# A change to a kernel

A Trainium2 kernel in raw Bass. Each change is traced through the code before it is run; then its result is given, and at the end why.

## The inputs

From the reference program:

~~~python
D_MODEL = 1024
BATCH = 1
SEQ = 512
DEPTH = 2
MEM_LEN = 256
EPS = 1e-6
NEG_INF = -1e30
FORCE_SCORE = 1e4
POOL_WIDTH = D_MODEL // 2
POOL_WINDOWS = (2, 4, 8, 16)
POOL_GROUPS = len(POOL_WINDOWS)
POOL_GROUP_DIM = POOL_WIDTH // POOL_GROUPS
DN_WIDTH = D_MODEL - POOL_WIDTH
DN_HEAD_DIM = 128
DN_HEADS = DN_WIDTH // DN_HEAD_DIM
DN_CONV = 4
DN_CHUNK = 64
A_SIZES = (POOL_WIDTH, DN_WIDTH, DN_WIDTH, DN_WIDTH, DN_WIDTH, DN_HEADS, DN_HEADS)
IN_A_COLS = POOL_WIDTH + 4 * DN_WIDTH + 2 * DN_HEADS
NSA_HEAD_DIM = 64
NSA_HEADS = D_MODEL // NSA_HEAD_DIM
NSA_GROUPS = 4
NSA_REP = NSA_HEADS // NSA_GROUPS
NSA_KV = NSA_GROUPS * NSA_HEAD_DIM
CMP_LEN = 32
CMP_STRIDE = 16
CMP_HIDDEN = 2 * NSA_HEAD_DIM
SLC_LEN = 64
SLC_TOP = 16
WINDOW = 512
NSA_QBLOCK = 32
C_SIZES = (D_MODEL, NSA_KV, NSA_KV, NSA_KV, NSA_KV, NSA_KV, NSA_KV, 3 * NSA_HEADS)
IN_C_COLS = D_MODEL + 6 * NSA_KV + 3 * NSA_HEADS
XA_HEADS = 4
XA_HEAD_DIM = D_MODEL // XA_HEADS
FF_DIM = 4 * D_MODEL
def setup_inputs(seed=0):
    out = dict(first_inputs(seed))
    for name, value in second_inputs(seed + 1).items():
        if name != "x":
            out[name + "_2"] = value
    return out
def setup_inputs(seed=0):
    import zlib
    import numpy as np
    out = dict(_drawn_inputs(seed))
    spreads = {}
    factors = {'c_pe_k': 8.0,
     'xa_ln': 8.0,
     'xa_mem_ln': 4.777,
     'a_q_gain_2': 8.0,
     'a_k_gain_2': 8.0,
     'a_sinks_2': 8.0,
     'b_conv_b_2': 8.0,
     'c_gamma_2': 8.0}
    for name, (base, spread) in spreads.items():
        noise = np.random.default_rng([zlib.crc32(name.encode()), seed]).standard_normal(out[name].shape)
        drawn = base * np.exp(spread * noise) if base else spread * noise
        out[name] = jnp.asarray(drawn.astype(out[name].dtype))
    for name, factor in factors.items():
        out[name] = (out[name] * factor).astype(out[name].dtype)
    return out
~~~

## The kernel

This version passes the check below. Parts that the changes do not touch are left out, as marked.

~~~python
from contextlib import ExitStack
import concourse.bass as bass
from concourse import mybir
F32 = mybir.dt.float32
U32 = mybir.dt.uint32
ALU = mybir.AluOpType
ACT = mybir.ActivationFunctionType
AX = mybir.AxisListType
P = 128
D = 1024
KB = D // P
T1 = 512
META = 16
T2 = T1 + META
# ... lines 15 to 69 left out
NORM = {}
def _norm(name, per, groups):
    global _b, _g
    before = list(NORM.values())[-1]["group0"] if NORM else 0
    NORM[name] = dict(per=per, groups=groups, block0=_b, group0=_g, index=len(NORM), before=before)
    _b += per * groups
    _g += groups
_norm("a", 8, 1)
_norm("dn_qk", 1, 8)
_norm("dn_o", 1, 4)
for _l in range(2):
    if _l:
        _norm("c", 8, 1)
    _norm(f"mem{_l}", 8, 1)
    _norm(f"xa{_l}", 8, 1)
    _norm(f"ff{_l}", 8, 1)
# ... lines 86 to 92 stand in the diff
PREPARED_IN = {"a": None, "mem0": "a_out", "xa0": "xv0", "ff0": "xo0", "c": "f20", "mem1": "c_out", "xa1": "xv1", "ff1": "xo1",
               "A0": "f21", "B": "A0_out", "C": "B_out", "A1": "C_out"}
# ... lines 95 to 101 left out
def normed(name):
    return NORM[name]["group0"] + NORM[name]["groups"]
def rooted(name):
    return NORM[name]["index"] + 1
# ... lines 106 to 112 left out
def build(nc, x_dram, mem_in, meta_in, w_tiles, w_narrow, w_cmp, consts, pick_halves, params, out, stop=None):
    ctx = ExitStack()
    with ctx:
        def sb(name, shape, dt=F32):
            return ctx.enter_context(nc.sbuf_tensor(name, shape, dt))
        def sem(name):
            return ctx.enter_context(nc.semaphore(name))
# ... lines 120 to 123 left out
        AUX = sb("AUX", [P, 20 * T2])
        SCR = sb("SCR", [P, 12 * T2])
# ... lines 126 to 129 left out
        PL = ctx.enter_context(nc.psum_tensor("PL", [P, 4, 512], F32))
        PX = ctx.enter_context(nc.psum_tensor("PX", [P, 4, 512], F32))
        def K(name, a=0, b=None):
            at, w = CONST_AT[name]
            return cst[:, at + a:at + (w if b is None else b)]
# ... lines 135 to 137 left out
        def blocks(buf, T, at=0, n=None):
# ... lines 139 to 143 left out
        S2 = blocks(SCR, T2, 0, 12)
        res1 = resid[:, :, META:T2]
        ident = K("ident")
        sq_buf, std_buf = S2[:, 4:8], S2[:, 8:10]
# ... lines 148 to 161 left out
        norm_sq = sem("norm_sq")
        norm_sq_used = sem("norm_sq_used")
        norm_std = sem("norm_std")
# ... lines 165 to 167 left out
        norm_done = sem("norm_done")
# ... lines 169 to 200 left out
        wa_s, wa_max, wa_exp, wa_nrm, wa_tps, wa_pt, wa_o, wa_oc, wa_out = (
            sem(n) for n in ("wa_s", "wa_max", "wa_exp", "wa_nrm", "wa_tps", "wa_pt", "wa_o", "wa_oc", "wa_out"))
        wa_sink, wa_upper = sem("wa_sink"), sem("wa_upper")
# ... lines 204 to 210 stand in the diff
            sem(n) for n in ("hg_mul", "hg_ps", "hg_att", "hg_reg", "hg_act", "hg_z"))
        hg_kt, hg_ktsb, hg_o, hg_osb, hg_ds, hg_st = (
# ... lines 213 to 215 left out
        rows_out, max_in = sem("rows_out"), sem("max_in")
# ... lines 217 to 222 left out
        STEPS_BY = {n: sum(list(per.values())[:i + 1]) for i, n in enumerate(per)}
        SLOPE = [2.0 ** (-8.0 * (h + 1) / 16) for h in range(16)]
        N_S, N_BANK = 4, 3
# ... lines 226 to 230 left out
        def half(h):
            return slice(64 * (h % 2), 64 * (h % 2) + 64)
# ... lines 233 to 365 left out
        def memory_jobs():
            jobs = []
            for h in range(4):
                for i in range(4):
                    q = slice(P * i, P * i + P)
                    jobs.append(dict(nq=P, nk=MEM, scale=1.0 / 16, group=h * 4 + i, first=True, last=True,
                                     scores=[(Z1[:, 2 * h + e, q], xk[:, 2 * h + e, :]) for e in range(2)],
# ... lines 373 to 383 left out
        SWAPS = [(Z2[:, 8:10, :], S2[:, 4:6, :]), (Z2[:, 0:4, :], Z2[:, 12:16, :]), (Z2[:, 4:8, :], Z2[:, 16:20, :])]
        def swapped(b):
            return S2[:, b - 4, :] if b >= 8 else Z2[:, 12 + b, :]
# ... lines 387 to 389 left out
        def w_pair(kind, m):
            return 2 * ([n for n, k in enumerate(W_USES) if k == kind][m] % 2)
        N_W = 4 * NT2
        N_WS = 4
        wS = [SCR[:, 1040 * j:1040 * (j + 1)].rearrange("p (h k) -> p h k", h=4) for j in range(N_WS)]
        wPT = [SCR[:, 4160 + 1024 * j:4160 + 1024 * (j + 1)].rearrange("p (c n) -> p c n", c=2) for j in range(2)]
        w_nm, w_sm, w_rc = ([tiny[:, 16 * j + 4 * x:16 * j + 4 * x + 4] for j in range(N_WS)] for x in range(3))
# ... lines 397 to 402 stand in the diff
        STAGES = [("mem0", memory_jobs()), ("mem1", memory_jobs())]
        JOBS, job0, group0 = {}, {}, {}
# ... lines 405 to 445 left out
        vt_b = AUX[:, 0:5 * 2048].rearrange("p (j n) -> p j n", j=5)
        Doff = [0, 528, 928, 1200, 1344]
# ... lines 448 to 455 stand in the diff
        ML_PIECES = sorted(((j, c, a, e) for j in range(NT2) for c, a, e in pieces(P * j)), key=lambda t: (t[1], t[0]))
        NP = len(ML_PIECES)
# ... lines 458 to 468 left out
        def og_block(u):
            return Z2[:, 16 + u, :]
# ... lines 471 to 491 left out
        HG_LEVELS = [(2 * p + e, v) for p in range(4) for v in range(NV) for e in range(2)]
# ... lines 493 to 629 left out
        def _(pe):
# ... lines 631 to 637 left out
            def norm(name, ready=()):
                src, dst, gain, inv, T = norm_spec(name)
                N = NORM[name]
                G = N["groups"]
# ... lines 642 to 656 left out
                if G == 1:
                    rows, lhs = P, lambda b: K("ones")
                if G > 1:
                    rows, lhs, pick = G, lambda b: K("sum_row", 7 - b // N["per"], 7 - b // N["per"] + G), K("pick")
# ... lines 661 to 677 left out
            def linear(name, ready, source=None, prepared=None):
# ... lines 679 to 684 left out
                def block_ready(k):
                    if prepared and k < 7:
                        pe.wait_ge(xn_block, xn_blocks_before(prepared) + k + 1)
                    elif prepared:
                        pe.wait_ge(norm_done, normed(prepared))
# ... lines 690 to 727 left out
            def unit(name, u, prepared=None):
# ... lines 729 to 732 left out
                for k in range(KB):
                    if prepared:
                        pe.wait_ge(*((xn_block, xn_blocks_before(prepared) + k + 1) if k < 7
                                     else (norm_done, normed(prepared))))
# ... lines 737 to 740 left out
            def row_sums(name, b):
                N = NORM[name]
                G, at, bb = N["groups"], 2 * (N["index"] % 2), N["block0"] + b
                pe.wait_ge(norm_sq, bb + 1)
# ... lines 745 to 758 stand in the diff
                G = N["groups"]
                if g == 0:
                    pe.wait_ge(norm_rows, rooted(name))
                if g >= 2:
                    pe.wait_ge(norm_done, N["group0"] + g - 1)
                for c, a, e in halves(norm_spec(name)[-1]):
                    mm = pe.matmul(PX[:, 2 * (g % 2) + c, 0:e - a], K("pick", P * g, P * g + P)[0:G, :],
                                   std_buf[0:G, N["index"] % 2, a:e], start=True, stop=True)
                mm.then_inc(norm_bc, 1)
            def attention(name):
                jobs, J0, G0 = JOBS[name], job0[name], group0[name]
                pe.wait_ge(t_sb, nt[0])
                def scores(n):
                    job, J = jobs[n], J0 + n
                    if J >= N_BANK:
                        pe.wait_ge(sc_exp, J - N_BANK + 1)
                    for e, (q, k) in enumerate(job["scores"]):
                        mm = pe.matmul(sc_bank[J % N_BANK][0:job["nq"], 0:job["nk"]], q, k, start=e == 0,
                                       stop=e == len(job["scores"]) - 1)
                    mm.then_inc(sc_ps, 1)
                def turn(n):
                    job, J = jobs[n], J0 + n
                    pe.wait_ge(sc_nrm, J + 1)
                    if J >= N_BANK:
                        pe.wait_ge(pt_sb, J - N_BANK + 1)
                    nq = job["nq"]
                    for c, (k0, kn, _) in enumerate(job["chunks"]):
                        mm = pe.transpose(pt_bank[J % N_BANK][0:kn, P * c:P * c + nq], Sbuf[J % N_S][0:nq, k0:k0 + kn],
                                          ident[0:nq, 0:nq])
                    mm.then_inc(pt_ps, 1)
                def values(n):
                    job, J = jobs[n], J0 + n
                    G = G0 + job["group"]
# ... lines 792 to 811 left out
            def delta():
# ... lines 813 to 824 left out
                def turned(i):
                    blk, c = (8, 4)[i // 4], i % 4
                    if i >= 2:
                        pe.wait_ge(kv_sb, i - 1)
                    for h in range(H4):
                        mm = pe.transpose(PX[:, 1 + 2 * (i % 2), P * h:P * h + P], A1[:, blk + h, P * c:P * c + P], ident)
                    mm.then_inc(kv_ps, 1)
# ... lines 832 to 1032 left out
            def nsa():
# ... lines 1034 to 1109 left out
                def scores(unit):
# ... lines 1111 to 1126 left out
                def turn(n):
# ... lines 1128 to 1139 left out
                def values(unit):
# ... lines 1141 to 1171 left out
            def window(i):
# ... lines 1173 to 1175 left out
                def gate_part(u, k0, k1):
# ... lines 1177 to 1218 left out
                gate_part(2, 0, KB)
                pe.wait_ge(pick_in, 16 * (i + 1))
                for x in range(2):
                    pe.wait_ge(*((wq_v, 2 * i + 2) if x == 0 else (wq_rs, i + 1)))
                    at = w_pair("kb", x)
                    for c, a, e in halves(T2):
# ... lines 1225 to 1241 stand in the diff
                def turn(m):
                    nq, k0, k1 = w_span(m // 4)
                    if m:
                        pe.wait_ge(wa_pt, N_W * i + m)
                    for h in range(4):
                        if h % 2 == 0:
# ... lines 1248 to 1254 stand in the diff
                    q_tile, g = m // 4, m % 4
                    nq, k0, k1 = w_span(q_tile)
                    pe.wait_ge(wa_pt, N_W * i + m + 1)
                    if m >= 2:
                        pe.wait_ge(wa_oc, N_W * i + m - 1)
                    for c, a in enumerate(range(k0, k1, P)):
# ... lines 1261 to 1267 stand in the diff
                pe.wait_ge(wq_kd, 2 * i + 2)
                pe.wait_ge(wq_kn, 2 * i + 2)
                for x in range(2):
# ... lines 1271 to 1283 stand in the diff
                quadrants(n + "_out", [(wa_out, N_W * (i + 1))])
            def mlstm():
# ... lines 1286 to 1342 left out
                def values(s):
# ... lines 1344 to 1356 left out
                def totals(h, c):
                    n, first = 2 * h + c, 0 if c else P
                    pe.wait_ge(ml_keys, n + 1)
                    if n:
                        pe.wait_ge(ml_den, n)
                    if c == 0:
                        pe.matmul(PX[:, 3, 0:P], K("ones"), Dbuf[h % 2][:, 0:P], start=True, stop=True)
                    pe.matmul(PX[:, 3, first:HALF], K("ones"), key_sum[:, c * HALF + first:(c + 1) * HALF],
                              start=True, stop=True).then_inc(ml_total, 1)
                pe.wait_ge(vt_sb, 20)
                products(0)
                for s in range(ML_STEPS):
# ... lines 1369 to 1372 left out
                    values(s)
# ... lines 1374 to 1377 left out
                totals(7, 1)
                pe.wait_ge(ml_sb, 16)
# ... lines 1380 to 1390 stand in the diff
                    j, q = CV_STEPS[n]
                    w = min(P, T2 - P * j)
# ... lines 1393 to 1411 left out
                def level(h, v):
                    m = HG_LEVELS.index((h, v))
                    if m >= 2:
                        before = HG_LEVELS[m - 2]
                        pe.wait_ge(*((hg_att, HG_FILLS.index(before) + 1) if before in HG_FILLS
# ... lines 1417 to 1509 left out
        def _(act):
# ... lines 1511 to 1547 left out
            def joined_squares(b):
# ... lines 1549 to 1554 left out
                for x in range(2):
# ... lines 1556 to 1559 left out
                    act.activation(sq, res1[:, b, :], ACT.Square,
                                   scale=Q("final_ln", b, b + 1) if x else 1.0).then_inc(norm_sq, 1)
# ... lines 1562 to 1565 left out
            def norm_root(name):
# ... lines 1567 to 1570 left out
                rows = P if N["groups"] == 1 else N["groups"]
                act.activation(pair(std_buf[0:rows, N["index"] % 2, 0:T], T), psb(PX[0:rows], 2 * (N["index"] % 2), T),
                               ACT.Sqrt, scale=inv, bias=(K("eps", 2, 3) if name == "A0" else K("eps", 0, 1))[0:rows]
                               ).then_inc(norm_std, 1)
# ... lines 1575 to 1607 left out
            def square(name, b):
                bb = NORM[name]["block0"] + b
                if bb >= 4:
                    act.wait_ge(norm_sq_used, bb - 3)
                act.activation(sq_buf[:, bb % 4, 0:norm_spec(name)[-1]], norm_spec(name)[0][b], ACT.Square).then_inc(norm_sq, 1)
            def root(name):
                N, T = NORM[name], norm_spec(name)[-1]
                G = N["groups"]
                act.wait_ge(norm_sq_used, N["block0"] + N["per"] * G)
                act.wait_ge(norm_done, N["before"])
                act.activation(pair(std_buf[0:G, N["index"] % 2, 0:T], T), psb(PX[0:G], 2 * (N["index"] % 2), T),
                               ACT.Sqrt, scale=norm_spec(name)[3], bias=K("eps", 0, 1)[0:G]).then_inc(norm_std, 1)
            def attention(name):
                jobs, J0 = JOBS[name], job0[name]
                def exps(n):
                    job, J = jobs[n], J0 + n
                    nq, b = job["nq"], J % N_S
                    act.wait_ge(sc_max, J + 1)
                    src, scale = sc_bank[J % N_BANK], job["scale"]
                    if J >= N_S:
                        act.wait_ge(pt_ps, J - N_S + 1)
                    act.activation(Sbuf[b][0:nq, 0:job["nk"]], src[0:nq, 0:job["nk"]], ACT.Exp, scale=scale,
                                   bias=nm[b][0:nq], accum_out=sm[b][0:nq]).then_inc(sc_exp, 1)
                def turned(n):
# ... lines 1632 to 1650 left out
            def delta(ready):
# ... lines 1652 to 1693 left out
                def turned(i):
                    c = i % 4
                    act.wait_ge(kv_ps, i + 1)
                    if i % 4 == 0:
                        act.wait_ge(norm_done, NORM["dn_qk"]["group0"] + (4 if i == 0 else 8))
                    for h in range(H4):
                        ins = act.activation((vtm, ktm)[i // 4][:, c, h, :], PX[:, 1 + 2 * (i % 2), P * h:P * h + P], ACT.Copy,
                                             scale=(beC, kdC)[i // 4][:, c, h:h + 1])
                    ins.then_inc(kv_sb, 1)
# ... lines 1703 to 1735 left out
            def nsa(ready):
# ... lines 1737 to 1788 left out
                def exps(n):
                    S = nsa_rows(n)
                    act.wait_ge(na_max, n + 1)
                    if NSA[n][0] == "cmp":
                        act.activation(S, S, ACT.Exp, scale=0.125).then_inc(na_exp, 1)
                        return
                    S, j = S[:, 0:P * (NSA[n][2] + 1)], NSA_JOB[n] % N_JS
                    act.activation(S, S, ACT.Exp, scale=-1.0, bias=job_nm[:, j:j + 1], accum_out=job_sm[:, j:j + 1]).then_inc(na_exp, 1)
                def turned(n):
                    act.wait_ge(na_tps, n + 1)
                    if NSA[n][0] == "cmp":
# ... lines 1800 to 1802 left out
                        act.activation(cPT[pr % 2], nsa_bank(n)[0:64, :], ACT.Copy).then_inc(na_pt, 1)
# ... lines 1804 to 1807 left out
                    act.activation(PTpair[m % N_PT][:, 0:w], nsa_bank(n)[:, 0:w], ACT.Copy).then_inc(na_pt, 1)
# ... lines 1809 to 1817 left out
            def window(i, ready):
                n = f"A{i}"
                norm(n, ready)
                for g in range(6):
# ... lines 1822 to 1824 left out
                    for b in ((2 * g - 2, 2 * g - 1) if g else ()):
                        act.wait_ge(psum_free, LIN[n + "_in"]["unit0"] + 3 + b)
                        act.activation(qk_sq[b], Z2[:, b, :], ACT.Square).then_inc(wq_sq, 1)
                act.wait_ge(wq_sum, i + 1)
                act.activation(pair(qk_rows, T2), psb(PX[0:74], w_pair("sum", 0), T2), ACT.Sqrt, scale=1.0 / 64,
                               bias=K("eps", 0, 1)[0:74]).then_inc(wq_root, 1)
                for j, (rows, turned_rows) in enumerate(SWAPS):
                    for q in range(4):
                        to = 32 * (q + 1 - 2 * (q % 2))
                        act.dma_start(turned_rows[to:to + 32], rows[32 * q:32 * q + 32]).then_inc(act_in[j], 16)
# ... lines 1835 to 1843 left out
                act.activation(vdup[0:META, 4, :, 0:64], src, ACT.Copy).then_inc(wq_v, 1)
                def open_gate(u):
                    act.wait_ge(psum_free, LIN[n + "_z"]["unit0"] + 3 + u)
                    act.activation(zgate[:, u, :], zgate[:, u, :], ACT.Silu).then_inc(wq_z, 1)
                open_gate(0)
                act.wait_ge(wq_tps, i + 1)
                at = w_pair("rs", 0)
                for x in range(2):
                    for nq, t0, t1 in ((P, 0, 4), (META, 4, 5)):
                        rows = PX[0:nq, at, 74 * t0:74 * t1].rearrange("p (i r) -> p i r", r=74)[:, :, 64 * x:64 * x + 8]
                        ins = act.activation(w_rs[0:nq, t0:t1, 0:16].rearrange("p i (g x e) -> p i g x e", g=4, x=2)[:, :, :, x, :],
# ... lines 1855 to 1869 stand in the diff
                    act.wait_ge(wa_sink, N_W * i + m + 1)
                    act.wait_ge(wa_max, N_W * i + m + 1)
                    for h in range(4):
                        S = wS[j][0:nq, h, 0:k1 - k0 + 1]
                        ins = act.activation(S, S, ACT.Exp, scale=-1.0, bias=w_nm[j][0:nq, h:h + 1],
                                             accum_out=w_sm[j][0:nq, h:h + 1])
                    ins.then_inc(wa_exp, 1)
                def turned(m):
                    nq, k0, k1 = w_span(m // 4)
                    act.wait_ge(wa_tps, N_W * i + m + 1)
                    if m >= 2:
# ... lines 1881 to 1894 stand in the diff
            def mlstm(ready):
                norm("B", ready)
                quadrants("B_in")
                def values_turned(n):
# ... lines 1899 to 1901 left out
                    act.activation(vt_b[0:w, j, 512 * q:512 * q + 512], PX[0:w, 2 + n % 2, :], ACT.Copy).then_inc(vt_sb, 1)
                for b in range(16):
# ... lines 1904 to 1914 left out
                    if b == 10:
                        act.wait_ge(ml_tps, 1)
                        act.activation(mlc[:, 0:4, :], PX[:, 0, 0:32].rearrange("p (c h) -> p c h", c=4), ACT.Copy)
                        act.activation(mlc[0:META, 4, :], PX[0:META, 0, 32:40], ACT.Copy).then_inc(ml_col, 1)
                    act.wait_ge(conv_done, 12 + b + 1)
                    act.activation(Z2[:, b, :], sq_buf[:, b % 4, :], ACT.Silu, bias=Q("b_conv_b", b, b + 1)).then_inc(conv_act, 1)
                def open_og(u):
                    act.wait_ge(psum_free, LIN["B_og"]["unit0"] + 3 + u)
                    act.activation(og_block(u), og_block(u), ACT.Sigmoid).then_inc(ml_og, 1)
                for u in range(OG_EARLY):
                    for n in range(*V_AFTER.get(32 + u, (0, 0))):
                        values_turned(n)
                    open_og(u)
                def exponentials(h):
# ... lines 1929 to 1967 stand in the diff
            def hgrn(ready):
                norm("C", ready)
# ... lines 1970 to 1977 left out
                for n, (j, q) in enumerate(CV_STEPS):
                    w = min(P, T2 - P * j)
                    act.wait_ge(vt_ps, 20 + n + 1)
                    act.activation(vt_c[0:w, j, 512 * q:512 * q + 512], PX[0:w, 2 + n % 2, :], ACT.Copy).then_inc(vt_sb, 1)
# ... lines 1982 to 1991 left out
                def output(h, c):
# ... lines 1993 to 1995 left out
                    act.activation(Z2[:, h, P * c:P * c + w], PL[:, 1 + 2 * (m % 2), 0:w], ACT.Copy).then_inc(hg_osb, 1)
                def keys_turned(h):
                    act.wait_ge(hg_kt, h + 1)
                    act.activation(kTt[h % 2], PX[:, 2, :].rearrange("p (c t) -> p c t", c=4), ACT.Copy).then_inc(hg_ktsb, 1)
                def open_gate(u):
                    act.wait_ge(psum_free, LIN["C_z"]["unit0"] + 3 + u)
                    act.activation(zC[:, u, :], zC[:, u, :], ACT.Silu).then_inc(hg_z, 1)
# ... lines 2003 to 2052 left out
        def _(dve):
# ... lines 2054 to 2067 left out
                dve.tensor_tensor(acc_buf[:, 0:T], acc_buf[:, 0:T], sq_buf[:, (N["block0"] + b) % 4, 0:T],
                                  ALU.add).then_inc(norm_sq_used, 1)
# ... lines 2070 to 2097 left out
            def norm(name):
                src, dst, gain, inv, T = norm_spec(name)
                N = NORM[name]
                rows = P if N["groups"] == 1 else N["groups"]
# ... lines 2102 to 2133 left out
            def copy_out(name, u):
                L = LIN[name]
                dve.wait_ge(lin_done, 2 * (L["tile0"] + (u // 2) * L["ks"] + L["ks"] - 1) + u % 2 + 1)
                from_psum(name, pair(evac(name)[1][:, u, :], L["T"]), psb(PL, 2 * (u % 2), L["T"]))
# ... lines 2138 to 2307 left out
                    freed(dve.tensor_tensor(hi[:, low], hi[:, low] if kind == "add" else u_high, m["m4"], ALU.subtract))
# ... lines 2309 to 2312 left out
            def attention(name):
                jobs, J0, G0 = JOBS[name], job0[name], group0[name]
                def bias_max(n):
                    job, J = jobs[n], J0 + n
                    nq, nk, b = job["nq"], job["nk"], J % N_S
                    dve.wait_ge(sc_ps, J + 1)
                    src = sc_bank[J % N_BANK][0:nq, 0:nk]
                    step(dve.tensor_reduce(mx[b][0:nq], src, AX.X, ALU.max))
                    dve.tensor_scalar(nm[b][0:nq], mx[b][0:nq], -job["scale"], None, ALU.mult).then_inc(sc_max, 1)
                def normalise(n):
                    job, J = jobs[n], J0 + n
                    nq, nk, b = job["nq"], job["nk"], J % N_S
                    dve.wait_ge(sc_exp, J + 1)
                    step(dve.reciprocal(rc[b][0:nq], sm[b][0:nq]))
                    S = Sbuf[b][0:nq, 0:nk]
                    dve.tensor_scalar(S, S, rc[b][0:nq], 1.0, ALU.mult, ALU.mult).then_inc(sc_nrm, 1)
                def output(n):
# ... lines 2330 to 2332 left out
                    G = G0 + job["group"]
                    dve.wait_ge(pv_done, J + 1)
                    for e, o in enumerate(job["outs"]):
                        ins = dve.tensor_copy(o, PL[:, 2 * (G % 2), P * e:P * e + job["nq"]])
# ... lines 2337 to 2353 left out
            def nsa():
# ... lines 2355 to 2410 left out
                def turned(n):
                    if not turned_by_dve(n):
                        return
                    m, w = NSA_JOB[n], P * (NSA[n][2] + 1)
                    dve.wait_ge(na_tps, n + 1)
                    if m >= N_PT:
                        dve.wait_ge(na_v, m - N_PT + 1)
                    dve.tensor_copy(PTpair[m % N_PT][:, 0:w], nsa_bank(n)[:, 0:w]).then_inc(na_pd, 1)
# ... lines 2419 to 2447 left out
            def delta():
# ... lines 2449 to 2481 left out
                for u in range(LIN["a_in"]["units"]):
# ... lines 2483 to 2497 left out
                    if u == 14:
                        rows = std_buf[0:8, 1, 0:T1]
# ... lines 2500 to 2577 left out
                dve.wait_ge(norm_done, normed("dn_o"))
                mark(dve.tensor_tensor(X1[:, 4:8, :], Z1[:, 12:16, :], Z1[:, 16:20, :], ALU.mult))
                linear("a_out")
            def window(i):
# ... lines 2582 to 2584 left out
                def scaled_residual(t):
                    f, g = factors("final"), norm_spec("final")[2]
                    if t == 2:
                        dve.wait_ge(norm_std, rooted("final"))
# ... lines 2589 to 2593 left out
                    if t == 4:
                        ins.then_inc(norm_done, 1)
                def tables(t):
                    if t == 0:
                        counted(dve.tensor_scalar(cos_q, K("cos"), Q("q_gain", i, i + 1), None, ALU.mult))
                        dve.tensor_scalar(cos_k, K("cos"), Q("k_gain", i, i + 1), None, ALU.mult).then_inc(wq_tab, 1)
# ... lines 2600 to 2605 left out
                def rope(r):
                    b, tmp = ROPED[r], S2[:, r % 2, :]
                    dve.wait_ge(act_in[swap_of(b)], 64 * (i + 1) + 16)
                    gain = Q("k_gain_s" if b >= 8 else "q_gain_s", i, i + 1)
                    step(dve.scalar_tensor_tensor(tmp, swapped(b), gain, K("sin"), ALU.mult, ALU.mult))
                    dve.wait_ge(wq_cos, 10 * i + r + 1)
# ... lines 2612 to 2623 stand in the diff
                    dve.wait_ge(wq_rope, 10 * i + x + 1)
                    dve.tensor_tensor(pair(k, T2), psb(PX, w_pair("kb", x), T2), pair(k, T2), ALU.mult).then_inc(wq_kn, 1)
                rope(6)
                rope(7)
# ... lines 2628 to 2635 stand in the diff
                    nq, k0, k1 = w_span(q_tile)
                    j, b0 = m % N_WS, k0 - P * (q_tile - 1)
                    dve.wait_ge(wa_s, N_W * i + m + 1)
                    if m >= N_WS:
# ... lines 2640 to 2646 stand in the diff
                    ins.then_inc(wa_max, 1)
                def normalise(m):
                    nq, k0, k1 = w_span(m // 4)
                    j = m % N_WS
                    dve.wait_ge(wa_exp, N_W * i + m + 1)
                    dve.reciprocal(w_rc[j][0:nq], w_sm[j][0:nq]).then_inc(wa_nrm, 1)
                    dve.wait_ge(wa_nrm, inverted(i, m))
                    for h in range(2):
                        S = wS[j][0:nq, h, 0:k1 - k0]
                        ins = dve.tensor_scalar(S, S, w_rc[j][0:nq, h:h + 1], None, ALU.mult)
                    ins.then_inc(wa_nrm, 1)
                def outputs(m):
# ... lines 2659 to 2680 stand in the diff
                    dve.wait_ge(wa_out, N_W * i + 17 + g)
                    sums_head(n + "_out", 0, PAIRS[g])
                    sums_tail(n + "_out", 0, PAIRS[g])
                quadrants(n + "_out")
            def mlstm():
# ... lines 2686 to 2734 left out
                def denominator(h, c):
                    cs = slice(c * HALF, (c + 1) * HALF)
                    dve.wait_ge(ml_total, 2 * h + c + 1)
# ... lines 2738 to 2740 left out
                    dve.scalar_tensor_tensor(den, PX[:, 3, 0:HALF], -1.0, den, ALU.mult, ALU.max).then_inc(ml_den, 1)
# ... lines 2742 to 2824 left out
                src, dst, gain, inv, T = norm_spec("B_h")
                N, z0 = NORM["B_h"], LIN["B_z"]
                def gated(g):
                    for b in (2 * g, 2 * g + 1):
                        dve.wait_ge(ml_z, b + 1)
                        ins = dve.scalar_tensor_tensor(dst[b], src[b], gain[b], z_block(b), ALU.mult, ALU.mult)
                    ins.then_inc(norm_done, 1)
                for i in range(8):
# ... lines 2833 to 2849 stand in the diff
                        dve.wait_ge(norm_done, N["group0"] + g + 1)
                        for b in (2 * g, 2 * g + 1):
                            dve.tensor_tensor(dst[b], dst[b], spread_row("B_h", g), ALU.mult).then_inc(gate_done, 1)
# ... lines 2853 to 2859 left out
            def hgrn():
# ... lines 2861 to 2882 left out
                def block_decays(L):
                    n = DEC[2 * L].shape[2]
                    pairs = DEC[L][:, :, 0:2 * n].rearrange("p h (n u) -> p h n u", u=2)
# ... lines 2886 to 2975 left out
                def gated(g):
                    dve.wait_ge(hg_z, g + 1)
                    dve.scalar_tensor_tensor(dst[g], src[g], gain[g], zC[:, g, :], ALU.mult, ALU.mult).then_inc(norm_done, 1)
                for u in range(5, 8):
                    copy_out("C_z", u)
                    if u == 5:
                        dve.wait_ge(norm_std, rooted("C_o"))
                        rows = std_buf[0:8, N["index"] % 2, 0:T]
# ... lines 2984 to 3003 left out
            for layer in LAYERS:
                if layer == "delta":
                    delta()
                elif layer in ("mem0", "mem1"):
# ... lines 3008 to 3011 left out
                    dve.wait_ge(norm_done, normed(f"xa{l}"))
# ... lines 3013 to 3035 left out
        def _(pool):
            def window(i):
# ... lines 3038 to 3041 left out
                def sink(m):
                    nq, k0, k1 = w_span(m // 4)
                    s = 16 * i + 4 * (m % 4)
                    if m >= N_WS:
                        pool.wait_ge(wa_tps, N_W * i + m - N_WS + 1)
                    pool.tensor_copy(wS[m % N_WS][0:nq, :, k1 - k0], nsink[0:nq, s:s + 4]).then_inc(wa_sink, 1)
                def normalise_upper(m):
                    nq, k0, k1 = w_span(m // 4)
                    j = m % N_WS
                    pool.wait_ge(wa_nrm, inverted(i, m))
                    for h in range(2, 4):
                        S = wS[j][0:nq, h, 0:k1 - k0]
                        ins = pool.tensor_scalar(S, S, w_rc[j][0:nq, h:h + 1], K("ones", 0, 1)[0:nq], ALU.mult, ALU.mult)
                    ins.then_inc(wa_upper, 1)
                def gated(m):
                    q_tile, g = m // 4, m % 4
                    nq = w_span(q_tile)[0]
                    cols = slice(P * q_tile, P * q_tile + nq)
                    pool.wait_ge(wa_oc, N_W * i + m + 1)
                    o = Z2[:, 12 + 2 * g:14 + 2 * g, cols]
                    pool.tensor_tensor(o, o, zgate[:, 2 * g:2 * g + 2, cols], ALU.mult).then_inc(wa_out, 1)
                pool.wait_ge(wa_nrm, 1)
                pool.wait_ge(wq_rope, 10 * i + 10)
# ... lines 3065 to 3082 stand in the diff
                pool.wait_ge(amile, 5)
                pool.dma_start(head_rows[8:16, :], r2).then_inc(rows_out, 16)
                pool.wait_ge(rows_out, 32)
                pool.wait_ge(conv_act, 28)
                for h in range(8):
                    if h:
                        pool.wait_ge(ml_d, h)
                    pool.dma_start(nMB, head_rows[h, :].partition_broadcast(P)).then_inc(max_in, 16)
# ... lines 3091 to 3100 stand in the diff
                pool.wait_ge(norm_rows, rooted(name))
                pool.dma_start(norm_scratch[8 * i:8 * i + 8, 0:T], rows).then_inc(spread_out, 16)
                pool.wait_ge(spread_out, 16 * (i + 1))
# ... lines 3104 to 3134 left out
            for i in range(2):
                if f"win{i}" in LAYERS:
                    if i == 0:
                        pool.wait_ge(norm_done, normed("final"))
# ... lines 3139 to 3241 left out
~~~

## The check

Each version is built for the chip and then run in the instruction-level simulator with its race detector on. The run must end, and the outputs must be finite and agree with the reference within bounds. A version can fail by a data race, a semaphore race, a deadlock, NaN or inf, wrong values, a read of memory that it has not written, or a refusal by the build. The simulator fills memory that was never written with NaN and refuses most reads of bytes that still belong to an earlier tile.

## Change 1, to the kernel above

~~~diff
--- before.py
+++ after.py
@@ -86,7 +86,7 @@
 _norm("A0", 8, 1)
 _norm("final", 8, 1)
 _norm("B", 8, 1)
-_norm("B_h", 1, 8)
+_norm("B_h", 2, 8)
 _norm("C", 8, 1)
 _norm("C_o", 1, 8)
 _norm("A1", 8, 1)
@@ -204,7 +204,7 @@
         conv_done, conv_act = sem("conv_done"), sem("conv_act")
         ml_d, ml_exp, ml_kq, ml_p, ml_acc, ml_sb, ml_den, ml_out = (
             sem(n) for n in ("ml_d", "ml_exp", "ml_kq", "ml_p", "ml_acc", "ml_sb", "ml_den", "ml_out"))
-        ml_keys, ml_total, ml_added = sem("ml_keys"), sem("ml_total"), sem("ml_added")
+        ml_keys, ml_total = sem("ml_keys"), sem("ml_total")
         vt_ps, vt_sb, fl_ps, fl_sb, ml_nar, ml_rows, ml_tps, ml_col, ml_og, ml_z = (
             sem(n) for n in ("vt_ps", "vt_sb", "fl_ps", "fl_sb", "ml_nar", "ml_rows", "ml_tps", "ml_col", "ml_og", "ml_z"))
         hg_mul, hg_ps, hg_att, hg_reg, hg_act, hg_z = (
@@ -397,6 +397,13 @@
         w_rs = tiny[:, 112:212].rearrange("p (i r) -> p i r", i=5)
         def inverted(i, m):
             return 2 * (N_W * i + m) + 2
+        N_FIRST_TILE = 4
+        def w_scores(m, e):
+            return PX[:, e, 256 * (m % 2):256 * (m % 2) + 256] if m < N_FIRST_TILE else PX[:, 2 * (m % 2) + e, :]
+        def w_turned(m, c):
+            return PX[:, 2, :] if m < N_FIRST_TILE else PL[:, c, :]
+        def w_values(m):
+            return PX[:, 3, 256 * (m % 2):256 * (m % 2) + 256] if m < N_FIRST_TILE else PL[:, 2 + m % 2, :]
         def w_span(i):
             k0 = max(0, P * (i - 1))
             return min(P, T2 - P * i), k0, min(T2, P * i + P)
@@ -448,8 +455,6 @@
         Dw = 1360
         Dbuf = [SCR[:, 1360 * j:1360 * (j + 1)] for j in range(2)]
         HALF = T2 // 2
-        head_sq = [vt_b[:, 0:3, 256 * h:256 * h + T2 // 3] for h in range(8)]
-        other_sq = S2[:, 11, :]
         nMB = SCR[:, 2720:2720 + T2]
         emB = [SCR[:, 2720 + T2:2720 + 2 * T2], std_buf[:, NORM["B_h"]["index"] % 2, :]]
         key_sum = S2[:, 10, :]
@@ -745,14 +750,6 @@
                 for c, a, e in halves(norm_spec(name)[-1]):
                     mm = pe.matmul(PX[0:G, at + c, 0:e - a], K("sum_row", 7 - b // N["per"], 7 - b // N["per"] + G),
                                    sq_buf[:, bb % 4, a:e], start=b == 0, stop=b == N["per"] * G - 1)
-                mm.then_inc(norm_sq_used, 1)
-            def head_sums(h):
-                at = 2 * (NORM["B_h"]["index"] % 2)
-                pe.wait_ge(ml_added, 16 * (h + 1))
-                for c, j in enumerate((slice(0, 2), slice(2, 3))):
-                    n = T2 // 3 * (j.stop - j.start)
-                    mm = pe.matmul(PX[0:8, at + c, 0:n].rearrange("p (j t) -> p j t", t=T2 // 3), K("sum_row", 7 - h, 15 - h),
-                                   head_sq[h][:, j, :], start=h == 0, stop=h == 7)
                 mm.then_inc(norm_sq_used, 1)
             def row_spread(name, g):
                 N = NORM[name]
@@ -1225,17 +1222,19 @@
                         mm = pe.matmul(PX[:, at + c, 0:e - a], pick64[:, P * x:P * x + P], qk_rows[:, a:e],
                                        start=True, stop=True)
                     mm.then_inc(wq_kbc, 1)
-                for u in range(3, 6):
-                    gate_part(u, 0, KB)
+                gate_part(3, 0, KB)
                 def scores(m):
                     q_tile, g = m // 4, m % 4
                     nq, k0, k1 = w_span(q_tile)
-                    if m >= 2:
-                        pe.wait_ge(wa_max, N_W * i + m - 1)
+                    if m == N_FIRST_TILE + 1:
+                        pe.wait_ge(wa_pt, N_W * i + m - 1)
+                        pe.wait_ge(wa_oc, N_W * i + m - 1)
+                    elif m >= 2:
+                        pe.wait_ge(wa_max, N_W * i + (m if m == N_FIRST_TILE else m - 1))
                     w = k1 - k0
                     for x in range(2):
                         for e in range(2):
-                            mm = pe.matmul(PX[0:nq, 2 * (m % 2) + e, w * x:w * x + w],
+                            mm = pe.matmul(w_scores(m, e)[0:nq, w * x:w * x + w],
                                            Z2[half(e), 2 * g + x, P * q_tile:P * q_tile + nq], keyp[half(e), g, e, k0:k1],
                                            start=True, stop=True)
                     mm.then_inc(wa_s, 1)
@@ -1248,7 +1247,7 @@
                             pe.wait_ge(*((wa_upper, N_W * i + m + 1) if h else (wa_nrm, inverted(i, m) + 1)))
                         for c, a in enumerate(range(k0, k1, P)):
                             kn = min(P, k1 - a)
-                            mm = pe.transpose(PL[0:kn, c, nq * h:nq * h + nq], wS[m % N_WS][0:nq, h, P * c:P * c + kn],
+                            mm = pe.transpose(w_turned(m, c)[0:kn, nq * h:nq * h + nq], wS[m % N_WS][0:nq, h, P * c:P * c + kn],
                                               ident[0:nq, 0:nq])
                     mm.then_inc(wa_tps, 1)
                 def values(m):
@@ -1261,7 +1260,7 @@
                         kn = min(P, k1 - a)
                         pairs = wPT[m % 2][0:kn, c, 0:4 * nq].rearrange("p (x e t) -> p e x t", x=2, e=2)
                         for e in range(2):
-                            mm = pe.matmul(PL[half(e), 2 + m % 2, 0:2 * nq].rearrange("p (x t) -> p x t", x=2),
+                            mm = pe.matmul(w_values(m)[half(e), 0:2 * nq].rearrange("p (x t) -> p x t", x=2),
                                            vdup[0:kn, a // P, g, 0:64], pairs[:, e], start=c == 0, stop=a + P >= k1)
                     mm.then_inc(wa_o, 1)
                 pe.wait_ge(wq_rope, 10 * i + 10)
@@ -1271,13 +1270,29 @@
                     pe.wait_ge(key_half[x], 32 * (i + 1))
                 scores(0)
                 scores(1)
-                gate_part(6, 0, KB)
+                gate_part(4, 0, KB)
+                turn(0)
+                scores(2)
+                gate_part(5, 0, 4)
+                turn(1)
+                values(0)
+                scores(3)
+                gate_part(5, 4, KB)
+                turn(2)
+                values(1)
+                gate_part(6, 0, 4)
+                turn(3)
+                values(2)
+                gate_part(6, 4, KB)
+                values(3)
+                scores(4)
                 gate_part(7, 0, KB)
+                scores(5)
                 pe.wait_ge(psum_free, evacuated(n + "_z"))
-                for m in range(N_W + 1):
+                for m in range(N_FIRST_TILE, N_W + 1):
                     if m + 2 < N_W:
                         scores(m + 2)
-                    if m:
+                    if m > N_FIRST_TILE:
                         values(m - 1)
                     if m < N_W:
                         turn(m)
@@ -1380,11 +1395,9 @@
                 pe.wait_ge(psum_free, LIN["B_z"]["unit0"] + 2 + Z_FILLED)
                 for i in range(8):
                     unit("B_z", Z_FILLED + i)
-                    if i == 0:
-                        pe.wait_ge(ml_den, 16)
-                    if i < 2:
-                        for h in range(4 * i, 4 * i + 4):
-                            head_sums(h)
+                    if i < 3:
+                        for b in range(6 * i, min(6 * i + 6, 16)):
+                            row_sums("B_h", b)
                 quadrants("B_out", source=(gate_done, GATE0["B_z"], 1), px_read="B_h")
             def hgrn():
                 def values_turned(n):
@@ -1855,15 +1868,14 @@
                                              rows.rearrange("p i (g e) -> p i g e", g=4), ACT.Copy, scale=-0.125)
                 ins.then_inc(wq_rs, 1)
                 open_gate(1)
-                open_gate(2)
                 for x in range(2):
                     act.wait_ge(wq_kn, 2 * i + x + 1)
                     act.dma_start(keyp[64:128, 2 * x, 1, :], Z2[0:64, 8 + x, :]).then_inc(key_half[x], 16)
                     act.dma_start(keyp[0:64, 2 * x + 1, 0, :], Z2[64:128, 8 + x, :]).then_inc(key_half[x], 16)
                     act.activation(keyp[0:64, 2 * x, 0, :], Z2[0:64, 8 + x, :], ACT.Copy)
                     act.activation(keyp[64:128, 2 * x + 1, 1, :], Z2[64:128, 8 + x, :], ACT.Copy).then_inc(wq_kd, 1)
-                for u in range(3, 6):
-                    open_gate(u)
+                open_gate(2)
+                open_gate(3)
                 def exps(m):
                     nq, k0, k1 = w_span(m // 4)
                     j = m % N_WS
@@ -1881,14 +1893,22 @@
                         act.wait_ge(wa_o, N_W * i + m - 1)
                     for c, a in enumerate(range(k0, k1, P)):
                         kn = min(P, k1 - a)
-                        ins = act.activation(wPT[m % 2][0:kn, c, 0:4 * nq], PL[0:kn, c, 0:4 * nq], ACT.Copy)
+                        ins = act.activation(wPT[m % 2][0:kn, c, 0:4 * nq], w_turned(m, c)[0:kn, 0:4 * nq], ACT.Copy)
                     ins.then_inc(wa_pt, 1)
                 exps(0)
                 exps(1)
-                open_gate(6)
+                turned(0)
+                exps(2)
+                turned(1)
+                exps(3)
+                turned(2)
+                turned(3)
+                for u in (4, 5, 6):
+                    open_gate(u)
+                exps(4)
                 open_gate(7)
-                for m in range(N_W):
-                    if 2 <= m + 1 < N_W:
+                for m in range(N_FIRST_TILE, N_W):
+                    if m + 1 < N_W:
                         exps(m + 1)
                     turned(m)
                 quadrants(n + "_out")
@@ -1929,39 +1949,23 @@
                     act.wait_ge(ml_d, h + 1)
                     act.activation(Dbuf[h % 2][:, 0:Doff[4]], Dbuf[h % 2][:, 0:Doff[4]], ACT.Exp)
                     act.activation(Dbuf[h % 2][0:META, Doff[4]:Dw], Dbuf[h % 2][0:META, Doff[4]:Dw], ACT.Exp).then_inc(ml_exp, 1)
-                def head_squares(h):
-                    act.wait_ge(ml_out, 2 * h + 2)
-                    if h == 0:
-                        act.wait_ge(rows_out, 32)
-                    act.activation(head_sq[h], og_block(2 * h).rearrange("p (j t) -> p j t", j=3), ACT.Square)
-                    if h:
-                        act.wait_ge(ml_added, 16 * h)
-                    act.activation(other_sq, og_block(2 * h + 1), ACT.Square).then_inc(norm_sq, 1)
                 exponentials(0)
                 for s in range(ML_STEPS):
                     h, p = divmod(s, NP)
                     done = FILL_AT.get(s - 1)
                     if done and done[0] == "B_og" and done[2] == 1:
                         open_og(done[1])
-                    if p == 5 and h:
-                        head_squares(h - 1)
                     if p == 6 and h < 7:
                         exponentials(h + 1)
-                head_squares(7)
+                act.wait_ge(ml_out, 16)
+                for b in range(16):
+                    square("B_h", b)
                 def open_z(u):
                     act.wait_ge(psum_free, LIN["B_z"]["unit0"] + 3 + u)
                     act.activation(z_block(u), z_block(u), ACT.Silu).then_inc(ml_z, 1)
-                def head_root():
-                    N = NORM["B_h"]
-                    act.wait_ge(norm_sq_used, N["block0"] + 8)
-                    act.wait_ge(norm_done, N["before"])
-                    rows, at, n = std_buf[0:8, N["index"] % 2, :], 2 * (N["index"] % 2), 2 * T2 // 3
-                    act.activation(rows[:, 0:n], PX[0:8, at, 0:n], ACT.Sqrt, scale=1.0 / 256, bias=K("eps", 0, 1)[0:8])
-                    act.activation(rows[:, n:T2], PX[0:8, at + 1, 0:T2 - n], ACT.Sqrt, scale=1.0 / 256,
-                                   bias=K("eps", 0, 1)[0:8]).then_inc(norm_std, 1)
                 for u in range(Z_FILLED):
                     open_z(u)
-                head_root()
+                root("B_h")
                 for u in range(Z_FILLED, 16):
                     open_z(u)
                 quadrants("B_out")
@@ -2612,12 +2616,13 @@
                     dve.tensor_tensor(Z2[:, b, :], Z2[:, b, :], tmp, ALU.add).then_inc(wq_rope, 1)
                 dve.wait_ge(wq_root, i + 1)
                 dve.reciprocal(qk_rows, qk_rows).then_inc(wq_row, 1)
-                for r in range(4):
+                for r in range(3):
                     rope(r)
                 copy_out(n + "_z", 0)
+                rope(3)
+                copy_out(n + "_z", 1)
                 rope(4)
                 rope(5)
-                copy_out(n + "_z", 1)
                 for x in range(2):
                     dve.wait_ge(wq_kbc, 2 * i + x + 1)
                     k = Z2[:, 8 + x, :]
@@ -2628,8 +2633,7 @@
                 copy_out(n + "_z", 2)
                 rope(8)
                 rope(9)
-                for u in range(3, 6):
-                    copy_out(n + "_z", u)
+                copy_out(n + "_z", 3)
                 dve.wait_ge(wq_rs, i + 1)
                 def bias_max(m):
                     q_tile, g = m // 4, m % 4
@@ -2640,7 +2644,7 @@
                         dve.wait_ge(wa_tps, N_W * i + m - N_WS + 1)
                     for h in range(4):
                         s = 16 * i + 4 * g + h
-                        src = PX[0:nq, 2 * (m % 2) + h % 2, (h // 2) * (k1 - k0):(h // 2 + 1) * (k1 - k0)]
+                        src = w_scores(m, h % 2)[0:nq, (h // 2) * (k1 - k0):(h // 2 + 1) * (k1 - k0)]
                         ins = dve.tensor_tensor_reduce(wS[j][0:nq, h, 0:k1 - k0], K("band", b0, b0 + k1 - k0)[0:nq], src,
                                                        w_rs[0:nq, q_tile, 4 * g + h:4 * g + h + 1], nsink[0:nq, s:s + 1],
                                                        ALU.add, ALU.min, w_nm[j][0:nq, h:h + 1])
@@ -2659,22 +2663,34 @@
                     q_tile, g = m // 4, m % 4
                     nq = w_span(q_tile)[0]
                     dve.wait_ge(wa_o, N_W * i + m + 1)
-                    src = PL[:, 2 + m % 2, 0:2 * nq].rearrange("p (x t) -> p x t", x=2)
+                    src = w_values(m)[:, 0:2 * nq].rearrange("p (x t) -> p x t", x=2)
                     dve.tensor_copy(Z2[:, 12 + 2 * g:14 + 2 * g, P * q_tile:P * q_tile + nq], src).then_inc(wa_oc, 1)
                 bias_max(0)
                 bias_max(1)
+                normalise(0)
+                copy_out(n + "_z", 4)
+                normalise(1)
+                bias_max(2)
+                outputs(0)
+                bias_max(3)
+                normalise(2)
+                copy_out(n + "_z", 5)
+                outputs(1)
+                normalise(3)
+                outputs(2)
                 copy_out(n + "_z", 6)
-                normalise(0)
+                outputs(3)
+                bias_max(4)
                 copy_out(n + "_z", 7)
-                for m in range(N_W + 2):
-                    if m + 2 < N_W:
-                        bias_max(m + 2)
-                    if 1 <= m < N_W:
-                        normalise(m)
-                    if m >= 2:
-                        outputs(m - 2)
+                for m in range(N_FIRST_TILE, N_W):
+                    if m + 1 < N_W:
+                        bias_max(m + 1)
+                    normalise(m)
+                    if m > N_FIRST_TILE:
+                        outputs(m - 1)
                     if m in (4, 5):
                         weight_sums(n + "_out", 0, m - 4)
+                outputs(N_W - 1)
                 if i == 0:
                     dve.wait_ge(norm_done, normed("final"))
                 for g in range(4):
@@ -2833,17 +2849,18 @@
                     u = Z_FILLED + i
                     dve.wait_ge(lin_done, 2 * z0["tile0"] + u + 1)
                     from_psum("B_z", pair(z_block(u), T2), psb(PL, 2 * (u % 2), T2))
-                    if i == 2:
+                    if i == 3:
                         dve.wait_ge(norm_std, rooted("B_h"))
                         rows = std_buf[0:8, N["index"] % 2, 0:T]
                         dve.reciprocal(rows, rows).then_inc(norm_rows, 1)
-                        for g in range(4):
-                            gated(g)
                     if i == 7:
                         dve.wait_ge(gate_done, GATE0["B_z"] + 8)
                         sums_head("B_out", 0, (0, 4))
                         sums_tail("B_out", 0, (0, 4))
-                    for g in ({4: (0, 1), 5: (2, 3, 4), 6: (5,), 7: (6, 7)}.get(i, ())):
+                    if i == 3:
+                        for g in range(4):
+                            gated(g)
+                    for g in ((2 * i - 8, 2 * i - 7) if i >= 4 else ()):
                         if g >= 4:
                             gated(g)
                         dve.wait_ge(spread_in[g // 2], 32)
@@ -3065,18 +3082,15 @@
                 for m in range(N_WS - 1):
                     sink(m)
                 for m in range(N_W):
-                    if m == 2:
+                    normalise_upper(m)
+                    if m == 6:
                         pool.wait_ge(wq_z, 8 * i + 8)
-                    normalise_upper(m)
-                    if m >= 2:
-                        gated(m - 2)
+                    for o in ((2 * m - 12, 2 * m - 11) if 6 <= m < 10 else (m - 2,) if m >= 10 else ()):
+                        gated(o)
                     if m + N_WS - 1 < N_W:
                         sink(m + N_WS - 1)
                 gated(N_W - 2)
                 gated(N_W - 1)
-            def squares_added(h):
-                pool.wait_ge(norm_sq, NORM["B_h"]["block0"] + h + 1)
-                pool.dma_start(head_sq[h], other_sq.rearrange("p (j t) -> p j t", j=3), accum_op=ALU.add).then_inc(ml_added, 16)
             def head_rows_spread():
                 pool.wait_ge(mile, 5)
                 pool.dma_start(head_rows[0:8, :], rb).then_inc(rows_out, 16)
@@ -3091,10 +3105,6 @@
                     if h >= 2:
                         pool.wait_ge(ml_out, 2 * h - 2)
                     pool.dma_start(emB[h % 2], head_rows[8 + h, :].partition_broadcast(P)).then_inc(inv_in[h % 2], 16)
-                    if h >= 2:
-                        squares_added(h - 2)
-                squares_added(6)
-                squares_added(7)
             def norm_spread(name):
                 i, T = SPREADS.index(name), norm_spec(name)[-1]
                 rows = std_buf[0:8, NORM[name]["index"] % 2, 0:T]
~~~

### Trace

1. Hunks in order.
   - `_norm("B_h", 2, 8)`: 16 blocks instead of 8; shifts later `block0`.
   - `ml_added` removed.
   - `w_scores`, `w_turned`, `w_values`: for m < 4, PX banks 0/1 halves, PX bank 2, PX bank 3 halves.
   - `head_sq`, `other_sq` and PE `head_sums` removed.
   - PE window: `scores` waits changed, operands through the helpers, order of m = 0..3 against gate units 4..7.
   - PE mlstm: `row_sums("B_h", b)` in place of `head_sums`; the `ml_den` wait goes.
   - ACT window: gates 2..7 moved, `turned` reads the helper.
   - ACT mlstm: `square("B_h", b)` and `root("B_h")` replace `head_squares` and `head_root`.
   - DVE window: `rope`, `copy_out`, `bias_max`, `normalise`, `outputs` reordered.
   - DVE mlstm: the reciprocal and `gated` move to i == 3.
   - Pool: `gated` delayed to m >= 6, `squares_added` removed.

2. Norm counts. `row_sums` emits one `norm_sq_used` per block, and the PE loop covers b 0..5, 6..11, 12..15: 16 blocks, matching `per * G`. `square` waits `bb - 3` for a four-slot ring. `root` waits `block0 + 16`. Row choice `7 - b // 2` gives 7 down to 0. The counts agree.

3. Did removing `pe.wait_ge(ml_den, 16)` expose PX bank 3, which `denominator` reads? `row_sums` starts with `pe.wait_ge(norm_sq, bb + 1)`; that increment comes from ACT after `act.wait_ge(ml_out, 16)`, and the head outputs depend on the denominators. The same wait covers `sq_buf`: S2 blocks 4..7 are SCR columns 2112..4223, over `Dbuf[1]`, `nMB` at 2720 and `emB[0]`, all consumed by the finished heads. `rows_out` was waited for by ACT only because `head_sq` overlaid `vt_b`; that write is gone. Closed on the printed lines.

4. Does mlstm block? ACT squares precede `open_z`; PE units need only DVE copies. Row sums end at i = 2, before DVE waits `norm_std` at i = 3. At i = 4 and 5, groups 0..3 give 8 `gate_done`, satisfying the wait at i = 7. Groups 4,5 at i = 6 need `ml_z` 12, and groups 6,7 at i = 7 need 16, after unit 15 is copied. No cycle, taking the eight units of the i loop as the last eight of 16.

5. Window shapes. `w_span(0)` is nq = 128, k0 = 0, k1 = 128, so w = 128. Scores use two 128-column pieces in a 256-column half. One transpose chunk fills 512 columns of bank 2. Values use 2*128 = 256 columns of bank 3. No operand crosses a bank.

6. Window progress, first tile.
   - PE: scores 0, 1, gate 4, turn 0, scores 2, first half of gate 5, turn 1, values 0, scores 3.
   - Turn 0 needs DVE normalise 0 and Pool upper 0; exps 0 needs only bias 0 and the sink.
   - DVE copy 4 needs gate 4, already issued. Bias 2 needs scores 2, after turn 0. Outputs 0 needs values 0, after turn 1, whose normalise 1 precedes it.
   - ACT turned 0 precedes exps 2, and turned 1 precedes exps 3.
   - Turn 3 needs normalise 3, after outputs 1; values 1 precedes turn 3 on PE.
   - Copy 6 follows values 2 and the second half of gate 6; copy 7 follows gate 7.

   `open_gate(7)` then lets `wq_z` reach 8i + 8. Pool first waits for it at m = 6. No deadlock.

7. Boundary at m = 4. `scores(4)` writes banks 0/1 after `wa_max` reaches N_W*i + 4: all four first-tile reads are done. `scores(5)` writes banks 2/3 after `wa_pt` and `wa_oc` reach 4: turns and value copies are done. `scores(6)` waits `wa_max` 5, bias 4. PL is used only after `evacuated(n + "_z")`. Middle trip m = 9: Pool `gated(7)` needs `wa_oc` 8, supplied in DVE trip 8. Last: `outputs(N_W - 1)` follows the loop, and the final two `gated` calls follow it. Closed.

8. Within the first tile, are the halves of one bank ordered between engines? `scores(0)` writes `PX[:, e, 0:256]`, banks 0 and 1, then increments `wa_s`. `scores(1)` follows directly. For m = 1 neither branch holds: m is not 5 and m is below 2, so there is no wait. It writes `PX[:, e, 256:512]`, the same banks, all 128 partitions. Meanwhile DVE `bias_max(0)` waits only `wa_s` >= N_W*i + 1 and reads `PX[0:128, h % 2, 0:256]`. Nothing orders these PE writes against that DVE read.

9. Are disjoint columns enough? The Trainium skill's PSUM page says a TensorE write and a VectorE access on one bank and 32-partition quadrant collide even at disjoint columns, with no arbitration, and must be guarded by bank. All four quadrants match here. In the earlier code, m = 0 used banks 0/1 and m = 1 banks 2/3, so this overlap did not exist.

10. Does a later wait repair the pattern? `scores(2)` waits `wa_max` N_W*i + 1, so bias 0 is done, but bias 1 may still be reading the other half of banks 0/1. `scores(3)` waits `wa_max` 2, while bias 2 may be reading. In bank 3, `values(1)` waits `wa_pt` 2 and no `wa_oc`, since m < 2; `outputs(0)` may be reading columns 0..255 as it writes 256..511. Several unordered same-bank pairs remain. Bank 2 is sound: turn m waits `wa_pt` m.

11. Values and written bytes. Every score uses `start=True, stop=True` in its own columns; values on tile 0 have a single chunk, so a cleared bank loses no partial sum. No unwritten byte is read. Wrong values or NaN are not indicated.

12. Forecast. Progress, counts and bytes close; the fault met is the PSUM bank sharing in the first query tile, first between `scores(1)` on PE and `bias_max(0)` on DVE, with no semaphore between them on any schedule. A checker that tests only overlapping bytes would let it through, which leaves some chance of passing. The expected result is a PSUM bank conflict reported as a data race.

Verdict before the run: it fails with a data race (chance of passing: 35 in 100).

### Result

The version failed with a data race.

~~~text
PsumBankConflict: PSUM bank conflict (core 0): DVE READ(PX) and the earlier PE WRITE(PX) both use PSUM bank 4, partitions 0-31, and nothing orders them: the earlier instruction is PE instruction #4974 and engine DVE is only synchronized with PE instructions through #4971.
Prior Instruction I-7292 :  PE Matmult out=[dt.float32@PX_set+384:[[2048, 128], [1, 128]]] in=[dt.float32@AUX_set+5536:[[10560, 64], [1, 128]], dt.float32@Z_set+1584:[[16896, 64], [1, 128]]] start_tensor_calc=True stop_tensor_calc=True tile_size=(64, 128) tile_position=(0, 0) 
Current Instruction I-20379 : DVE TENSOR_TENSOR_REDUCE_ADD_MIN wait:S[wa_s]>=1 out=[dt.float32@SCR_set:[[6336, 128], [1, 128]], dt.float32@tiny_set:[[288, 128], [1, 1]]] in=[dt.float32@cst_set+1159:[[4542, 128], [1, 128]], dt.float32@PX_set:[[2048, 128], [1, 128]], dt.float32@tiny_set+80:[[288, 128], [1, 1]], dt.float32@tiny_set+112:[[288, 128], [1, 1]]] isa_opcode=174 verify=True op_name=TENSOR_TENSOR_REDUCE_ADD_MIN rd1_en=True subdim=0 shape=CustomDveShape.TTSS imm2=0.0 row=1 perf_max=0 stateful=False 
~~~

## Trying a fix

Steps 8 and 10 found this. Bank 4 is `PX` bank 0: the PE Matmult at `PX_set+384` is a write of `scores(1)`, and the DVE reduction waiting `wa_s>=1` is `bias_max(0)`. First-tile `scores(m)` must wait for bias m-1; `values(m)`, likewise, for output m-1.

~~~diff
--- before.py
+++ after.py
@@ -1230,6 +1230,6 @@
                         pe.wait_ge(wa_pt, N_W * i + m - 1)
                         pe.wait_ge(wa_oc, N_W * i + m - 1)
-                    elif m >= 2:
-                        pe.wait_ge(wa_max, N_W * i + (m if m == N_FIRST_TILE else m - 1))
+                    elif m:
+                        pe.wait_ge(wa_max, N_W * i + (m if m <= N_FIRST_TILE else m - 1))
                     w = k1 - k0
                     for x in range(2):
@@ -1255,6 +1255,6 @@
                     nq, k0, k1 = w_span(q_tile)
                     pe.wait_ge(wa_pt, N_W * i + m + 1)
-                    if m >= 2:
-                        pe.wait_ge(wa_oc, N_W * i + m - 1)
+                    if m:
+                        pe.wait_ge(wa_oc, N_W * i + (m if m < N_FIRST_TILE else m - 1))
                     for c, a in enumerate(range(k0, k1, P)):
                         kn = min(P, k1 - a)
~~~

Each first-tile write to banks 0/1 or bank 3 now follows the DVE read of the preceding job, and that job's reader already follows its write. The added waits close no cycle: bias m-1 precedes the work needing `scores(m)`, and `outputs(m-1)` precedes `outputs(m)` without needing `values(m)`. From tile 1 on, the waits are unchanged. The remaining risk is a hidden fault in the reordered gates or in the `B_h` sums, whose buffers are partly left out. Chance of passing: 77 in 100.

The patched version failed with a data race.

~~~text
RaceCondition: Single-core race (core 0)
WRITE(SCR) without proper synchronization with prior op READ(SCR) which is DVE instruction #2367, but this WRITE is only synchronized with DVE instructions through #2366.
Prior Instruction I-20398 : DVE TensorTensor wait:S[lin_done]>=265 out=[dt.float32@AUX_set+2368:[[10560, 128], [1, 528]]] in=[dt.float32@PL_set:[[2048, 128], [512, 2], [1, 264]], dt.float32@SCR_set+4224:[[6336, 128], [1, 528]]] op=AluOpType.mult  update:S[psum_free]++1
Current Instruction I-14420 : ACT Activation wait:S[wa_tps]>=1 out=[dt.float32@SCR_set+4160:[[6336, 128], [1, 512]]] in=[dt.float32@PX_set+1024:[[2048, 128], [1, 512]], 0, 1, 0] func=ActivationFunctionType.Copy  update:S[wa_pt]++1
~~~

### A second try, on top of the first

The first fault is gone: the `PX` conflict no longer shows, and another fault of the change does. The ACT write at `SCR_set+4160` waiting `wa_tps>=1` is `turned(0)` filling `wPT[0]`, columns 4160 to 4671. The DVE multiply that raises `psum_free` is likely a gate `copy_out`; it reads 4224 to 4751, which is `std_buf[:, 0]`, the slot of the even-indexed A norms. Before the change every gate copy preceded any turn. Now copies 4 to 7 stand beside turns 0 to 3, so a wait for one copy would leave later ones reading overwritten factors. The first tile needs other storage: its jobs have one 512-column chunk each, so the two chunks of `wPT[1]`, 5184 to 6207, hold both ring slots clear of that row. Writer and reader must both use them.

~~~diff
--- before.py
+++ after.py
@@ -405,4 +405,6 @@
         def w_values(m):
             return PX[:, 3, 256 * (m % 2):256 * (m % 2) + 256] if m < N_FIRST_TILE else PL[:, 2 + m % 2, :]
+        def w_probs(m, c):
+            return wPT[1][:, 1 - m % 2, :] if m < N_FIRST_TILE else wPT[m % 2][:, c, :]
         def w_span(i):
             k0 = max(0, P * (i - 1))
@@ -1259,5 +1261,5 @@
                     for c, a in enumerate(range(k0, k1, P)):
                         kn = min(P, k1 - a)
-                        pairs = wPT[m % 2][0:kn, c, 0:4 * nq].rearrange("p (x e t) -> p e x t", x=2, e=2)
+                        pairs = w_probs(m, c)[0:kn, 0:4 * nq].rearrange("p (x e t) -> p e x t", x=2, e=2)
                         for e in range(2):
                             mm = pe.matmul(w_values(m)[half(e), 0:2 * nq].rearrange("p (x t) -> p x t", x=2),
@@ -1894,5 +1896,5 @@
                     for c, a in enumerate(range(k0, k1, P)):
                         kn = min(P, k1 - a)
-                        ins = act.activation(wPT[m % 2][0:kn, c, 0:4 * nq], w_turned(m, c)[0:kn, 0:4 * nq], ACT.Copy)
+                        ins = act.activation(w_probs(m, c)[0:kn, 0:4 * nq], w_turned(m, c)[0:kn, 0:4 * nq], ACT.Copy)
                     ins.then_inc(wa_pt, 1)
                 exps(0)
~~~

Turns 0 to 3 no longer touch columns 4224 to 4751. `turned(4)` returns to `wPT[0]` only after `open_gate(7)`, hence after gate copy 7, and `turned(5)` waits `wa_o` for value jobs 0 to 3. Within the tile the `wa_o` wait still guards each slot. The risk is a left-out user of columns 5184 to 6207 during the first tile, or another hidden fault in the reordered gates or `B_h`; no count changes. Chance of passing: 75 in 100.

The patched version passed the check.

The run confirms, in the simulator and not on a chip, that no conflict or race remains. The patch cures both faults. It gives up the overlap of `scores(1)` and `scores(3)` with the preceding bias, and of `values(3)` with `outputs(2)`; the other new waits repeat inherited order. The half-bank offsets now serve no purpose. That the message's multiply is a gate copy, and that columns 5184 to 6207 are free, rested partly on left-out lines.

## Why change 1 failed

For the first fault the deciding rule, one engine at a time on a bank and quadrant, is in the message and on the Trainium skill's PSUM page: a TensorE write against a VectorE read there is an error with wrong data even at disjoint columns. Before the change successive jobs used banks 0/1 and 2/3, and value jobs used PL banks 2 and 3. On hardware the run could end with that error and wrong scores when the two overlap in time.

For the second fault the rule is that storage may be rewritten only after its last reader. `turned(0)` inherits DVE order through `turn(0)` and `normalise(0)`, and copy 4 comes just after `normalise(0)`. Formerly PE passed `evacuated(n + "_z")` before any turn, which protected the norm row under `wPT[0]`. If copies 4 to 7 read that row, the overwritten factors would also give wrong gates.

The trace in hindsight. Step 8 found the first fault and step 9 supplied the rule. Step 10 is false twice. "bias 1 may still be reading": `turn(0)` precedes `scores(2)` on PE and waits for `normalise(0)`, queued on DVE behind `bias_max(1)`. "`outputs(0)` may be reading" during `values(1)`: `turn(2)` precedes it and waits for `normalise(2)`, queued behind `outputs(0)`. Besides `scores(1)`, the open pairs are `scores(3)` with `bias_max(2)`, which the step names, and `values(3)`, waiting `wa_oc` 2, with `outputs(2)`, which it misses. The patched version waits for 3 in both.

Step 12's "bytes close" is false: the trace checked PSUM storage for the early turns but not `wPT[0]`, which lies over `std_buf`. Step 11's "Wrong values or NaN are not indicated" fails for wrong values: it looked only at PSUM, and a gate copy that reads the overwritten row gives wrong gates. Step 3's "only because `head_sq` overlaid `vt_b`" is false: `rows_out` counts the stores of `rb` and `r2`, and it was the removed `other_sq` that overlaid `r2`. Step 12's doubt, a byte-only checker, is settled: the check goes by bank.

To carry over. When a change packs successive jobs into halves of one PSUM bank, check that each PE write is ordered, by its own wait or an inherited one, against the other engine's access to the neighbouring half wherever the two share a 32-partition quadrant. Follow waits inherited through earlier instructions on the queue before naming further pairs. When it also moves work ahead of a wait, check every SBUF buffer that the work writes against readers that used to finish first.
